# A change to a kernel

A Trainium2 kernel in Tile. Each change is traced through the code before it is run; then its result is given, and at the end why.

## The inputs

From the reference program:

~~~python
D_MODEL = 1024
BATCH = 1
SEQ = 512
DEPTH = 1
CHUNK = 64
D_MIX = D_MODEL
D_RNN = D_MIX // 2
RNN_BLOCKS = 8
RNN_BLOCK = D_RNN // RNN_BLOCKS
CONV_WIDTH = 4
RG_C = 8.0
N_HEADS = 8
HEAD_DIM = 64
D_ATTN = N_HEADS * HEAD_DIM
IDX_HEADS = 8
IDX_DIM = 64
TOPK_KEYS_MAX = 256
Q_BLOCK = 128
N_EXPERTS = 32
TOPK_EXPERTS = 4
D_FF = D_MODEL
SWIGLU_ALPHA = 1.702
SWIGLU_LIMIT = 7.0
MOE_BLOCK = 256
EPS = 1e-6
IN_SPLITS = [D_RNN, D_RNN, D_ATTN, D_ATTN, D_ATTN, IDX_HEADS * IDX_DIM, IDX_DIM, IDX_HEADS]
D_IN = sum(IN_SPLITS)
kernel_name = "hybrid_rglru_dsa_moe_adaln"
_drawn_inputs = setup_inputs
def setup_inputs(seed: int = 0) -> dict:
    key = jax.random.key(seed)
    ks = jax.random.split(key, 26)
    f32 = jnp.float32
    L = DEPTH
    def nrm(k, shape, scale):
        return jax.random.normal(k, shape, f32) * scale
    a_c = jax.random.uniform(ks[12], (L, D_RNN), f32, 0.81, 0.998)
    sig = a_c ** (1.0 / RG_C)
    return {
        "x": nrm(ks[0], (BATCH, SEQ, D_MODEL), 1.0),
        "c": nrm(ks[1], (BATCH, D_MODEL), 1.0),
        "w_ada": nrm(ks[2], (L, D_MODEL, 6 * D_MODEL), 0.5 * D_MODEL ** -0.5),
        "b_ada": nrm(ks[3], (L, 6 * D_MODEL), 0.02),
        "norm1_g": 1.0 + nrm(ks[4], (L, D_MODEL), 0.02),
        "w_in": nrm(ks[5], (L, D_MODEL, D_IN), D_MODEL ** -0.5),
        "conv_w": nrm(ks[6], (L, CONV_WIDTH, D_RNN), CONV_WIDTH ** -0.5),
        "conv_b": nrm(ks[7], (L, D_RNN), 0.02),
        "w_rg_a": nrm(ks[8], (L, RNN_BLOCKS, RNN_BLOCK, RNN_BLOCK), RNN_BLOCK ** -0.5),
        "b_rg_a": nrm(ks[9], (L, D_RNN), 0.02),
        "w_rg_x": nrm(ks[10], (L, RNN_BLOCKS, RNN_BLOCK, RNN_BLOCK), RNN_BLOCK ** -0.5),
        "b_rg_x": nrm(ks[11], (L, D_RNN), 0.02),
        "lru_lambda": jnp.log(sig) - jnp.log1p(-sig),
        "q_norm_g": 1.0 + nrm(ks[13], (L, HEAD_DIM), 0.02),
        "k_norm_g": 1.0 + nrm(ks[14], (L, HEAD_DIM), 0.02),
        "kidx_norm_g": 1.0 + nrm(ks[15], (L, IDX_DIM), 0.02),
        "rg_out_g": 1.0 + nrm(ks[16], (L, D_RNN), 0.02),
        "attn_out_g": 1.0 + nrm(ks[17], (L, D_ATTN), 0.02),
        "w_out": nrm(ks[18], (L, D_MIX, D_MODEL), D_MIX ** -0.5),
        "norm2_g": 1.0 + nrm(ks[19], (L, D_MODEL), 0.02),
        "w_router": nrm(ks[20], (L, D_MODEL, N_EXPERTS), D_MODEL ** -0.5),
        "b_router": nrm(ks[21], (L, N_EXPERTS), 0.01),
        "w1": nrm(ks[22], (L, N_EXPERTS, D_MODEL, 2 * D_FF), D_MODEL ** -0.5),
        "b1": nrm(ks[23], (L, N_EXPERTS, 2 * D_FF), 0.02),
        "w2": nrm(ks[24], (L, N_EXPERTS, D_FF, D_MODEL), D_FF ** -0.5),
        "b2": nrm(ks[25], (L, N_EXPERTS, D_MODEL), 0.02),
    }
def setup_inputs(seed=0):
    import zlib
    import numpy as np
    out = dict(_drawn_inputs(seed))
    spreads = {}
    factors = {'norm1_g': 3.487,
     'conv_b': 3.69,
     'b_rg_a': 8.0,
     'b_rg_x': 8.0,
     'q_norm_g': 8.0,
     'k_norm_g': 8.0,
     'kidx_norm_g': 4.812,
     'rg_out_g': 8.0,
     'attn_out_g': 8.0,
     'norm2_g': 3.954,
     'b_router': 7.618,
     'b1': 8.0,
     'b2': 43.744}
    for name, (base, spread) in spreads.items():
        noise = np.random.default_rng([zlib.crc32(name.encode()), seed]).standard_normal(out[name].shape)
        drawn = base * np.exp(spread * noise) if base else spread * noise
        out[name] = __import__('jax').numpy.asarray(drawn.astype(out[name].dtype))
    for name, factor in factors.items():
        out[name] = (out[name] * factor).astype(out[name].dtype)
    return out
~~~

## The kernel

This version passes the check below.

~~~python
from contextlib import ExitStack
import concourse.bass as bass
import concourse.tile as tile
from concourse import mybir
from concourse._compat import with_exitstack
F32 = mybir.dt.float32
F32R = mybir.dt.float32r
BF = mybir.dt.bfloat16
I32 = mybir.dt.int32
AF = mybir.ActivationFunctionType
OP = mybir.AluOpType
AX = mybir.AxisListType
PSUM = bass.MemoryType.PSUM
DRAM = bass.MemoryType.DRAM
S, D, H, HD, E, FF = 512, 1024, 8, 64, 32, 1024
NT = S // 128
KD = D // 128
EPS = 1e-6
NEG = -1.0e30
GONE = -3.0e38
LIMIT = 7.0
GLU_MAX = 6.9999532
CAP = 128
ARENA = 191
SLOT = 16
MAGIC = float(0x5F1FFFF9)
def at(ap, off, dims):
    return bass.AP(tensor=ap.tensor, offset=ap.offset + off, ap=dims)
@with_exitstack
def layer(ctx, tc, x, c, w_ada, b_ada, norm1_g, w_in, conv_w, conv_b, w_rg_a, b_rg_a, w_rg_x, b_rg_x,
          lru_lambda, q_norm_g, k_norm_g, kidx_norm_g, rg_out_g, attn_out_g, w_out, norm2_g,
          w_router, b_router, w1, b1, w2, b2, out, dbg=None):
    nc = tc.nc
    V, A, T, G = nc.vector, nc.scalar, nc.tensor, nc.gpsimd
    dbg = dbg or {}
    def dump(name, t):
        if name in dbg:
            nc.gpsimd.dma_start(dbg[name], t)
    const = ctx.enter_context(tc.tile_pool(name="const", bufs=1))
    dram = ctx.enter_context(tc.tile_pool(name="dram", bufs=1, space=DRAM))
    psp = ctx.enter_context(tc.tile_pool(name="psp", bufs=1, space=PSUM))
    base = (nc.sbuf_usable_end - ARENA * 1024) // 1024 * 1024
    views = {}
    h2_d = dram.tile([S, D], F32, name="h2_d")
    mod_d = dram.tile([4, D], F32, name="mod_d")
    out_rows = out[0]
    bk = [psp.tile([128, 512], F32, name=f"bank{i}") for i in range(8)]
    turn = {}
    def bank(*which):
        n = turn[which] = turn.get(which, -1) + 1
        return bk[which[n % len(which)]]
    def mem(kb, *shape, dt=F32):
        n = 1
        for d in shape:
            n *= d
        key = (kb, n, dt)
        if key not in views:
            assert kb * 1024 % 32 == 0 and kb * 1024 + n * (2 if dt == BF else 4) <= ARENA * 1024
            views[key] = nc.alloc_sbuf_tensor_at(f"mem{len(views)}", [128, n], dt, offset=base + int(kb * 1024)).ap()
        v = views[key]
        if len(shape) > 1:
            names = "abcd"[:len(shape)]
            v = v.rearrange(f"p ({' '.join(names)}) -> p {' '.join(names)}", **dict(zip(names, shape)))
        return v
    def pair(kb, blocks, n, per, src):
        step = per * n / 256
        raw = [mem(kb + step * j, per, n) for j in range(blocks // per)]
        for j, t in enumerate(raw):
            src(t, slice(j * per, j * per + per))
        return raw, [mem(kb + step * j, per, n, dt=F32R) for j in range(blocks // per)]
    R = [SLOT * i for i in range(7)]
    hh, hl = mem(R[5], KD, S, dt=F32R), mem(R[6], KD, S, dt=F32R)
    qiT = mem(R[3], H, S, dt=F32R)
    zq, zk = mem(R[3], NT, 512), mem(R[3] + 8, NT, 512)
    yR, yT = mem(R[4], 4, S), mem(R[4] + 8, 4, S)
    zv = mem(112, NT, 512)
    kiwi = mem(120, NT, HD + H)
    whi_at = (121.125, 131.375)
    wrt, cs32 = mem(139.375, KD, E), mem(140.375, KD, 32)
    xn = mem(141.625, NT, D)
    xr_gx = mem(141.625, 8, S + 3)
    xrp, gx = xr_gx[:, 0:4, :], xr_gx[:, 4:8, 0:S]
    kih, kil = mem(157.75, S, dt=F32R), mem(159.75, S, dt=F32R)
    score = [mem(161.75 + 2 * j, S) for j in range(2)]
    rls = [mem(165.75 + 2 * j, S) for j in range(2)]
    masks = mem(169.75, 1280)
    mask = [masks[:, 64 * i * (i + 1):64 * (i + 1) * (i + 2)] for i in range(NT)]
    kh = mem(141.625, H, S, dt=F32R)
    kl = mem(161.75, 4, S, dt=F32R)
    qT = mem(174.75, H, S, dt=F32R)
    Ps = [mem(121.125 + 2 * j, S) for j in range(4)]
    PTs = [mem(129.125 + 2 * j, 4, 128) for j in range(4)]
    part = mem(R[6], NT, D)
    g1r, A2r, sh2r, h2 = [mem(R[0] + 4 * j, D) for j in range(4)]
    sqB = mem(137.125, 4, 128)
    x2T = mem(157.75, KD, 128)
    jp = mem(187, 128, dt=I32)
    G.iota(jp, pattern=[[1, 128]], base=0, channel_multiplier=-1)
    ident = const.tile([128, 128], F32)
    V.tensor_scalar(ident, jp, 0.0, None, op0=OP.is_equal)
    later = const.tile([128, 128], BF)
    V.tensor_scalar(later, jp, 0.0, None, op0=OP.is_gt)
    onesb = const.tile([128, 128], BF)
    V.memset(onesb, 1.0)
    ones = const.tile([128, 1], F32)
    V.memset(ones, 1.0)
    slots = const.tile([128, 128], BF)
    G.iota(slots, pattern=[[1, 128]], base=0, channel_multiplier=0, allow_small_or_imprecise_dtypes=True)
    pcol = const.tile([128, 1], F32)
    G.iota(pcol, pattern=[[0, 1]], base=0, channel_multiplier=1, allow_small_or_imprecise_dtypes=True)
    fold = const.tile([128, E], F32)
    V.tensor_add(fold, ident[:, 0:32], ident[:, 32:64])
    V.tensor_add(fold, fold, ident[:, 64:96])
    V.tensor_add(fold, fold, ident[:, 96:128])
    g2r = const.tile([128, D], F32)
    def rstd_of(ss, n, name, t=None):
        if t is None:
            t = const.tile([128, 3, ss.shape[-1]], F32, name=name)
        v, y, q = t[:, 0], t[:, 1], t[:, 2]
        V.tensor_scalar(v, ss, 1.0 / n, EPS, op0=OP.mult, op1=OP.add)
        yi = y.bitcast(I32)
        V.tensor_scalar(yi, v.bitcast(I32), 1, None, op0=OP.logical_shift_right)
        V.tensor_scalar(yi, yi, -1.0, MAGIC, op0=OP.mult, op1=OP.add)
        for a, b in ((0.703952253, 0.703952253 * 2.38924456), (0.5, 1.5), (0.5, 1.5)):
            V.scalar_tensor_tensor(q, y, -a, v, op0=OP.mult, op1=OP.mult)
            V.tensor_mul(q, q, y)
            V.scalar_tensor_tensor(y, q, b, y, op0=OP.add, op1=OP.mult)
        return y
    def hilo(hi, lo, src, sub=None):
        A.copy(hi, src)
        (sub or V).tensor_sub(lo, src, hi)
    def mm3(p, ah, al, bh, bl, k, n):
        T.matmul(p, ah, bh, start=(k == 0), stop=False)
        T.matmul(p, al, bh, start=False, stop=False)
        T.matmul(p, ah, bl, start=False, stop=(k == n - 1))
    nc.sync.dma_start(xn, x[0].rearrange("(i p) d -> p i d", p=128))
    cc = const.tile([128, KD], F32)
    nc.scalar.dma_start(cc, at(c, 0, [[KD, 128], [1, KD]]))
    bcols = const.tile([128, 3, KD], F32)
    nc.scalar.dma_start(bcols[:, 0, :], at(b_ada, D, [[KD, 128], [1, KD]]))
    nc.scalar.dma_start(bcols[:, 1, :], at(b_ada, 0, [[KD, 128], [1, KD]]))
    nc.scalar.dma_start(bcols[:, 2, :], at(norm1_g, 0, [[KD, 128], [1, KD]]))
    wa_v = w_ada[0].rearrange("(p k) n -> p k n", k=KD)
    wi_v = w_in[0].rearrange("(p k) n -> p k n", k=KD)
    ada = [mem(R[3 + j], 4, D) for j in range(4)]
    def load_ada(v, k, n):
        t = ada[2 * (1 - v) + k // 4]
        nc.sync.dma_start(t[:, k % 4:k % 4 + n], wa_v[:, k:k + n, v * D:(v + 1) * D])
    load_ada(1, 0, 4)
    load_ada(1, 4, 4)
    load_ada(0, 0, 4)
    sv = mem(188, 128)[0:43]
    r0 = 0
    for src, n in ((conv_w, 16), (conv_b, 4), (b_rg_a, 4), (b_rg_x, 4), (lru_lambda, 4), (rg_out_g, 4), (attn_out_g, 4)):
        nc.scalar.dma_start(sv[r0:r0 + n, :], at(src, 0, [[128, n], [1, 128]]))
        r0 += n
    for src in (q_norm_g, k_norm_g, kidx_norm_g):
        nc.scalar.dma_start(sv[r0:r0 + 1, :], at(src, 0, [[0, 1], [0, 2], [1, 64]]))
        r0 += 1
    def load_vki(t, ks):
        nc.sync.dma_start(t[:, :, 0:256], wi_v[:, ks, 2304:2560])
        nc.sync.dma_start(t[:, :, 256:328], wi_v[:, ks, 3072:3144])
    def load_in(kb, c0, n=512):
        return pair(kb, KD, n, 2, lambda t, ks: nc.sync.dma_start(t, wi_v[:, ks, c0:c0 + n]))
    def part_of(t, a, b):
        return [v[:, :, a:b] for v in t[0]], [v[:, :, a:b] for v in t[1]]
    ss = const.tile([128, NT], F32)
    for i in range(NT):
        A.activation(mem(R[0] + 4 * i, D), xn[:, i, :], AF.Square, accum_out=ss[:, i:i + 1])
    w_vki = pair(R[2], KD, 328, 2, load_vki)
    for k in range(4, 8):
        load_ada(0, k, 1)
    w_qi = load_in(R[0], 2560)
    w_xr = load_in(R[1], 0)
    cs = const.tile([128, KD], F32)
    A.activation(cs, cc, AF.Tanh, scale=0.5)
    V.scalar_tensor_tensor(cs, cs, 1.0, cc, op0=OP.add, op1=OP.mult)
    V.tensor_scalar(cs32, cs[:, :, None].to_broadcast([128, KD, 32]), 0.5, None, op0=OP.mult)
    svt = const.tile([128, 43], F32)
    p0 = bank(7)
    T.transpose(p0[:, :43], sv, ident[:43, :43])
    V.tensor_copy(svt, p0[:, :43])
    V.tensor_scalar(svt[:, 20:28], svt[:, 20:28], 0.5, None, op0=OP.mult)
    cw = lambda j, b: svt[:, j * 4 + b:j * 4 + b + 1]
    cb = lambda b: svt[:, 16 + b:17 + b]
    bra = lambda b: svt[:, 20 + b:21 + b]
    brx = lambda b: svt[:, 24 + b:25 + b]
    grg = lambda b: svt[:, 32 + b:33 + b]
    gat = lambda b: svt[:, 36 + b:37 + b]
    gq, gk, gki = svt[:, 40:41], svt[:, 41:42], svt[:, 42:43]
    coef = const.tile([128, 4], F32)
    A.activation(coef, svt[:, 28:32], AF.Exp, scale=-1.0)
    A.activation(coef, coef, AF.Ln, bias=1.0)
    V.tensor_scalar(coef, coef, -4.0, None, op0=OP.mult)
    rs1 = rstd_of(ss, D, "rs1")
    for i in range(NT):
        V.tensor_scalar(xn[:, i, :], xn[:, i, :], rs1[:, i:i + 1], None, op0=OP.mult)
    pa = bank(6)
    for k in range(KD):
        for g in range(4):
            t = ada[2 * (g // 2) + k // 4][:, k % 4, :].rearrange("q (p j) -> q j p", j=KD)
            T.matmul(pa[32 * g:32 * g + 32, :], cs32[:, k, :], t[:, 4 * (g % 2):4 * (g % 2) + 4, :],
                     start=(k == 0), stop=(k == KD - 1))
    ada1 = mem(184.75, 512)
    V.tensor_copy(ada1, pa)
    pt = bank(7).rearrange("p (j m) -> p j m", j=4)
    for j in range(4):
        T.transpose(pt[:, j, :], ada1[:, j * 128:(j + 1) * 128], ident)
    A1 = const.tile([128, KD], F32)
    B1 = const.tile([128, KD], F32)
    for o, b, m in ((A1, 0, 0), (B1, 1, 64)):
        V.tensor_add(o.rearrange("p (g j) -> p g j", g=2), pt[:, :, m:m + 64:32].rearrange("p j g -> p g j"),
                     bcols[:, b, :].rearrange("p (g j) -> p g j", g=2))
    V.scalar_tensor_tensor(A1, A1, 1.0, bcols[:, 2, :], op0=OP.add, op1=OP.mult)
    for k in range(KD):
        p = bank(2, 3)
        for i in range(NT):
            T.transpose(p[:, i * 128:(i + 1) * 128], xn[:, i, k::KD], ident)
        h = mem(176.75 + 2 * (k % 4), S)
        V.tensor_scalar(h, p, A1[:, k:k + 1], B1[:, k:k + 1], op0=OP.mult, op1=OP.add)
        A.activation(hh[:, k, :], p, AF.Identity, scale=A1[:, k:k + 1], bias=B1[:, k:k + 1])
        (G if k % 2 else V).tensor_sub(hl[:, k, :], h, hh[:, k, :])
    npiece = [0]
    def split_in(raw, low, sub=None):
        npiece[0] += 1
        hi = mem(whi_at[(npiece[0] + 1) % 2], KD, raw[0].shape[2], dt=F32R)
        for q in range(4):
            hilo(hi[:, 2 * q:2 * q + 2], low[q], raw[q], sub)
        return hi, lambda k: low[k // 2][:, k % 2]
    def tok_piece(t, evac, sub=None):
        n = t[0][0].shape[2]
        hi, lo = split_in(*t, sub)
        for i in range(NT):
            p = bank(0, 1)
            sl = slice(i * 128, (i + 1) * 128)
            for k in range(KD):
                mm3(p[:, :n], hh[:, k, sl], hl[:, k, sl], hi[:, k, :], lo(k), k, KD)
            evac(i, p)
    def ch_piece(t, evac, b0, sub=None):
        hi, lo = split_in(*t, sub)
        for b in range(2):
            p = bank(0, 1)
            sl = slice(b * 128, (b + 1) * 128)
            for k in range(KD):
                mm3(p, hi[:, k, sl], lo(k)[:, sl], hh[:, k, :], hl[:, k, :], k, KD)
            evac(b0 + b, p)
    def halves(piece, t, evac, sub=None):
        for a in range(2):
            piece(part_of(t, 256 * a, 256 * a + 256), *evac(a), sub)
    def ev_vki(i, p):
        A.copy(zv[:, i, 256:512], p[:, 0:256])
        A.copy(kiwi[:, i, :], p[:, 256:328])
    def ev_tok(z, c0):
        return lambda i, p: A.copy(z[:, i, c0:c0 + 256], p[:, :256])
    def ev_qi(b, p):
        a, o = 2 * b, 2 * b + 1
        A.copy(qiT[0:64, a, :], p[0:64])
        V.tensor_sub(qiT[64:128, a, :], p[0:64], qiT[0:64, a, :])
        A.copy(qiT[64:128, o, :], p[64:128])
        V.tensor_sub(qiT[0:64, o, :], p[64:128], qiT[64:128, o, :])
    def ev_xr(b, p):
        A.copy(xrp[:, b, 3:], p)
    def ev_xg(b, p):
        A.activation(gx[:, b, :], p, AF.Gelu_apprx_tanh)
    hi, lo = split_in(*w_vki)
    ps = [bk[j] for j in (0, 1, 4, 5)]
    for k in range(KD):
        for i in range(NT):
            sl = slice(i * 128, (i + 1) * 128)
            mm3(ps[i][:, :328], hh[:, k, sl], hl[:, k, sl], hi[:, k, :], lo(k), k, KD)
    for i in range(NT):
        ev_vki(i, ps[i])
    halves(ch_piece, w_qi, lambda a: (ev_qi, 2 * a))
    ssk = const.tile([128, NT], F32)
    for i in range(NT):
        A.activation(rls[0][:, 0:HD], kiwi[:, i, 0:HD], AF.Square, accum_out=ssk[:, i:i + 1])
    rki = rstd_of(ssk, HD, "rki")
    p = bank(4, 5)
    for i in range(NT):
        kd = score[0].rearrange("p (i a d) -> p i a d", i=NT, a=2)[:, i]
        V.tensor_scalar(kd, kiwi[:, i, None, 0:HD].to_broadcast([128, 2, HD]), rki[:, i:i + 1], None, op0=OP.mult)
        T.transpose(p[:, i * 128:(i + 1) * 128], kd.rearrange("p a b -> p (a b)"), ident)
    A.activation(kih, p, AF.Copy, scale=gki)
    V.scalar_tensor_tensor(kil, p, gki, kih, op0=OP.mult, op1=OP.subtract)
    wis = const.tile([128, NT, H], F32)
    V.tensor_scalar(wis, kiwi[:, :, HD:], float(8 ** -0.5), None, op0=OP.mult)
    rl_n = [0]
    def scores(i):
        n = 128 * (i + 1)
        sc = score[i % 2]
        for h in range(H):
            p = bank(2, 3)
            q = qiT[:, h, i * 128:(i + 1) * 128]
            T.matmul(p[:, :n], q, kih[:, :n], start=True, stop=False)
            T.matmul(p[:, :n], q, kil[:, :n], start=False, stop=True)
            rl_n[0] += 1
            rl = rls[rl_n[0] % 2]
            A.activation(rl[:, :n], p[:, :n], AF.Relu, scale=float(HD ** -0.5))
            if h == 0:
                V.tensor_scalar(sc[:, :n], rl[:, :n], wis[:, i, 0:1], None, op0=OP.mult)
            else:
                V.scalar_tensor_tensor(sc[:, :n], rl[:, :n], wis[:, i, h:h + 1], sc[:, :n], op0=OP.mult, op1=OP.add)
        V.memset(sc[0:64, n - 64:n], NEG)
    m8s = [const.tile([128, 8], F32, name=f"m8{j}") for j in range(2)]
    def select(i):
        n = 128 * (i + 1)
        sc = score[i % 2]
        for r in range(16):
            m8 = m8s[r % 2]
            V.max(m8, sc[:, :n])
            V.match_replace(sc[:, :n], m8, sc[:, :n], GONE)
        V.tensor_scalar(mask[i], sc[:, :n], 0.5 * GONE, NEG, op0=OP.is_gt, op1=OP.mult)
    V.memset(mask[0], 0.0)
    V.memset(mask[0][0:64, 64:128], NEG)
    bd = mem(R[4] + 8, 2, 4, 128)
    def load_bd():
        G.memset(bd, 0.0)
        for g, w in enumerate((w_rg_a, w_rg_x)):
            for s in range(2):
                nc.scalar.dma_start(bd[s * 64:(s + 1) * 64, g, :, s * 64:(s + 1) * 64],
                                    w[0, s::2].rearrange("b i j -> i b j"))
    def rg_in(b):
        o = 174.75 + 8 * (b % 2)
        u, m, a2, ti = [mem(o + 2 * j, S) for j in range(4)]
        a = xrp[:, b, 3:]
        A.activation(u, xrp[:, b, 0:S], AF.Identity, scale=cw(0, b), bias=cb(b))
        for j in range(1, 4):
            V.scalar_tensor_tensor(u, xrp[:, b, j:j + S], cw(j, b), u, op0=OP.mult, op1=OP.add)
        for g, bias, t in ((0, bra(b), m), (1, brx(b), ti)):
            p = bank(7)
            T.matmul(p, bd[:, g, b, :], u, start=True, stop=True)
            A.activation(t, p, AF.Tanh, scale=0.5, bias=bias)
        A.activation(a, m, AF.Exp, scale=coef[:, b:b + 1], bias=coef[:, b:b + 1])
        A.activation(m, m, AF.Tanh, scale=coef[:, b:b + 1], bias=coef[:, b:b + 1])
        A.activation(a2, a, AF.Square)
        V.scalar_tensor_tensor(m, a2, 1.0, m, op0=OP.add, op1=OP.mult)
        V.scalar_tensor_tensor(u, ti, 1.0, u, op0=OP.add, op1=OP.mult)
    def rg_out(b):
        o = 174.75 + 8 * (b % 2)
        u, m = mem(o, S), mem(o + 2, S)
        G.tensor_mul(u, u, m)
        V.tensor_tensor_scan(m, xrp[:, b, 3:], u, 0.0, OP.mult, OP.add)
        V.tensor_mul(yR[:, b, :], gx[:, b, :], m)
    def rg(b0):
        for b in (b0, b0 + 1):
            rg_in(b)
        for b in (b0, b0 + 1):
            m = mem(174.75 + 8 * (b % 2) + 2, S)
            A.activation(m, m, AF.Sqrt, scale=-0.25)
        for b in (b0, b0 + 1):
            rg_out(b)
    scores(1)
    select(1)
    brt = const.tile([128, E], F32)
    nc.scalar.dma_start(brt, at(b_router, 0, [[0, 128], [1, E]]))
    nc.scalar.dma_start(wrt, w_router[0].rearrange("(p k) e -> p k e", k=KD))
    b1h = const.tile([128, FF], F32R)
    b1f = mem(174.75, FF)
    for q in range(2):
        for s in range(2):
            nc.scalar.dma_start(b1f[64 * q + 32 * s:64 * q + 32 * s + 32], b1[0, :, q * FF:(q + 1) * FF])
    b1o = b1f.rearrange("p (f two) -> p f two", two=2)[:, :, 1]
    V.tensor_scalar(b1o, b1o, 1.0, None, op0=OP.add)
    A.copy(b1h, b1f)
    for q in range(2):
        s = slice(64 * q + 32, 64 * q + 64)
        V.tensor_sub(b1h[s], b1f[s], b1h[s])
    G.memset(xrp[:, :, 0:3], 0.0)
    load_bd()
    w_xg = load_in(R[2], 512)
    halves(ch_piece, w_xr, lambda a: (ev_xr, 2 * a), G)
    scores(2)
    select(2)
    w_k = load_in(R[0], 1536)
    halves(ch_piece, w_xg, lambda a: (ev_xg, 2 * a), G)
    scores(3)
    select(3)
    dump("gx", gx)
    dump("xr", xrp)
    rg(0)
    rg(2)
    dump("yR", yR)
    w_q = load_in(R[1], 1024)
    halves(tok_piece, w_k, lambda a: (ev_tok(zk, 256 * a),), G)
    w_v = load_in(R[2], 2048, 256)
    halves(tok_piece, w_q, lambda a: (ev_tok(zq, 256 * a),), V)
    tok_piece(w_v, ev_tok(zv, 0), V)
    wo_v = w_out[0].rearrange("(b p) n -> p b n", p=128)
    wo = [pair(R[a], 4, D, 1, lambda t, bs, a=a: nc.sync.dma_start(t, wo_v[:, 4 * a + bs.start:4 * a + bs.stop]))
          for a in range(2)]
    def norm_heads(z, name, kb):
        sa = const.tile([128, NT * H], F32, name="sa" + name)
        for i in range(NT):
            sq = Ps[i].rearrange("p (h d) -> p h d", h=H)
            A.activation(sq, z[:, i].rearrange("p (h d) -> p h d", h=H), AF.Square)
            V.reduce_sum(sa[:, i * H:(i + 1) * H], sq, axis=AX.X)
        return rstd_of(sa, HD, name, mem(kb, 3, NT * H)).rearrange("p (i h) -> p i h", i=NT)
    def prep_k(pr, r):
        k2 = mem(R[4] + 8 + 4 * (pr % 2), NT, 2, 2, HD)
        for i in range(NT):
            z = zk[:, i, pr * 128:(pr + 1) * 128].rearrange("p (h d) -> p h d", h=2)
            (G if i == 3 else V).tensor_mul(k2[:, i], z[:, :, None, :].to_broadcast([128, 2, 2, HD]),
                         r[:, i, 2 * pr:2 * pr + 2, None, None].to_broadcast([128, 2, 2, HD]))
        for s in range(2):
            a = slice(64 * s, 64 * s + 64)
            p = bank(4, 5)
            for i in range(NT):
                T.transpose(p[:, i * 128:(i + 1) * 128], k2[:, i, s].rearrange("p a d -> p (a d)"), ident)
            A.activation(kh[:, 2 * pr + s, :], p, AF.Copy, scale=gk)
            V.scalar_tensor_tensor(kl[a, pr, :], p[a], gk[a], kh[a, 2 * pr + s, :], op0=OP.mult, op1=OP.subtract)
    def prep_q(pr):
        p = bank(4, 5)
        for i in range(NT):
            T.transpose(p[:, i * 128:(i + 1) * 128], zq[:, i, pr * 128:(pr + 1) * 128], ident)
        for s in range(2):
            a, b = slice(64 * s, 64 * s + 64), slice(64 - 64 * s, 128 - 64 * s)
            h = 2 * pr + s
            A.activation(qT[a, h, :], p[a], AF.Copy, scale=gq[a])
            V.scalar_tensor_tensor(qT[b, h, :], p[a], gq[a], qT[a, h, :], op0=OP.mult, op1=OP.subtract)
    rk = norm_heads(zk, "k", 157.75)
    for pr in range(4):
        prep_k(pr, rk)
    rq = norm_heads(zq, "q", 159.25)
    for i in range(NT):
        z = zq[:, i].rearrange("p (h d) -> p h d", h=H)
        (G if i == 3 else V).tensor_mul(z, z, rq[:, i, :, None].to_broadcast([128, H, HD]))
    for pr in range(4):
        prep_q(pr)
    natt = [0]
    def attend(i):
        n = 128 * (i + 1)
        ts = slice(i * 128, (i + 1) * 128)
        po = bank(6)
        for h in range(H):
            pr, s = h // 2, h % 2
            a = slice(64 * s, 64 * s + 64)
            p = bank(2, 3)
            T.matmul(p[:, :n], qT[:, h, ts], kh[:, h, :n], start=True, stop=False)
            T.matmul(p[:, :n], qT[a, h, ts], kl[a, pr, :n], start=False, stop=True)
            natt[0] += 1
            P, PT = Ps[natt[0] % 4], PTs[natt[0] % 4]
            st = const.tile([128, 3], F32, name="st", tag="st", bufs=4)
            V.tensor_tensor_reduce(P[:, :n], p[:, :n], mask[i], -float(HD ** -0.5), 3.0e38,
                                   OP.add, OP.min, st[:, 0:1])
            A.activation(P[:, :n], P[:, :n], AF.Exp, scale=-1.0, bias=st[:, 0:1], accum_out=st[:, 1:2])
            V.reciprocal(st[:, 2:3], st[:, 1:2])
            V.tensor_scalar(P[:, :n], P[:, :n], st[:, 2:3], None, op0=OP.mult)
            pp = bank(4, 5)
            for j in range(i + 1):
                T.transpose(pp[:, j * 128:(j + 1) * 128], P[:, j * 128:(j + 1) * 128], ident)
            A.copy(PT[:, 0:i + 1, :], pp[:, :n].rearrange("p (j q) -> p j q", j=i + 1))
            for j in range(i + 1):
                T.matmul(po[a, pr * 128:(pr + 1) * 128], zv[:, j, h * HD:(h + 1) * HD], PT[:, j, :],
                         start=(j == 0), stop=(j == i))
        A.copy(yT[:, :, ts], po.rearrange("p (r q) -> p r q", r=4))
    nld = [0]
    def modulate(st):
        va, vb = ((2, 4), (3, 5))[st]
        brow, rowf, n2row = [mem(R[5] + 10 + 2 * j, 512) for j in range(3)]
        for u, v in enumerate((va, vb)):
            nc.sync.dma_start(brow[64 * u:64 * u + 64, :], at(b_ada, v * D, [[512, 2], [0, 32], [1, 512]]))
        if st == 0:
            nc.sync.dma_start(n2row[64:128, :], at(norm2_g, 0, [[512, 2], [0, 32], [1, 512]]))
        p = bank(7)
        for k in range(KD):
            for g in range(4):
                v = (va, vb)[g // 2]
                nld[0] += 1
                t = mem(R[5] + 2 * (nld[0] % 5), 512)
                nc.sync.dma_start(t, wa_v[:, k, v * D + 512 * (g % 2):v * D + 512 * (g % 2) + 512])
                T.matmul(p[32 * g:32 * g + 32, :], cs32[:, k, :], t, start=(k == 0), stop=(k == KD - 1))
        V.tensor_add(rowf, p, brow)
        if st == 0:
            V.scalar_tensor_tensor(rowf[64:128, :], rowf[64:128, :], 1.0, n2row[64:128, :], op0=OP.add, op1=OP.mult)
        nc.sync.dma_start(mod_d[2 * st:2 * st + 2, :].rearrange("v (h n) -> (v h) n", h=2), rowf[0:128:32, :])
    def split_out(a, kb, g):
        raw, low = wo[a]
        hi = mem(kb, 4, D, dt=F32R)
        for b in range(4):
            A.activation(hi[:, b], raw[b][:, 0], AF.Copy, scale=g(b))
            V.scalar_tensor_tensor(low[b][:, 0], raw[b][:, 0], g(b), hi[:, b], op0=OP.mult, op1=OP.subtract)
        return hi, [v[:, 0] for v in low]
    def token_sums(p, sq, i):
        for b in range(4):
            T.matmul(p, sq[:, b, i * 128:(i + 1) * 128], ones, start=(b == 0), stop=(b == 3))
    ssA = const.tile([128, NT], F32)
    mh, ml = mem(R[3], 4, S, dt=F32R), mem(R[3] + 8, 4, S, dt=F32R)
    def rg_half():
        p = bank(7)
        sq = mem(R[6], 4, S)
        for b in range(4):
            A.activation(sq[:, b], yR[:, b], AF.Square)
        for i in range(NT):
            token_sums(p[:, i:i + 1], sq, i)
        V.tensor_copy(ssA, p[:, 0:NT])
        r = rstd_of(ssA, 512, "rA")
        for b in range(4):
            hilo(mh[:, b], ml[:, b], yR[:, b])
        wh, wl = split_out(0, R[2], grg)
        return r, wh, wl
    def rg_out_tile(i, r, wh, wl):
        for n in range(2):
            p = bank(0, 1)
            ns = slice(n * 512, (n + 1) * 512)
            for b in range(4):
                sl = slice(i * 128, (i + 1) * 128)
                mm3(p, mh[:, b, sl], ml[:, b, sl], wh[:, b, ns], wl[b][:, ns], b, 4)
            A.activation(part[:, i, ns], p, AF.Copy, scale=r[:, i:i + 1])
    def rows_of(st):
        for t, v in (((g1r, 0), (A2r, 1)), ((sh2r, 2), (g2r, 3)))[st]:
            nc.sync.dma_start(t, at(mod_d, v * D, [[0, 128], [1, D]]))
    def with_x(i):
        xt = mem(R[3] + 4 * (i % 2), D)
        nc.sync.dma_start(xt, x[0, i * 128:(i + 1) * 128, :])
        G.tensor_mul(part[:, i], part[:, i], g1r)
        G.tensor_add(part[:, i], part[:, i], xt)
    selb = const.tile([128, NT, E], BF)
    gts = const.tile([128, NT, E], F32)
    c0 = const.tile([128, E], F32)
    def router_weights():
        cols = const.tile([128, 2, KD], F32, name="cols2")
        for j in range(2):
            nc.sync.dma_start(cols[:, j, :], at(mod_d, (1 + j) * D, [[KD, 128], [1, KD]]))
        p = bank(7)
        for k in range(KD):
            T.matmul(p[:, :E], cols[:, 1, k:k + 1].to_broadcast([128, 128]), wrt[:, k, :], start=(k == 0), stop=(k == KD - 1))
        V.tensor_add(c0, p[:, :E], brt)
        V.tensor_mul(wrt, wrt, cols[:, 0, :, None].to_broadcast([128, KD, E]))
    def attn_out_tile(i, wh, wl):
        y = yT[:, :, i * 128:(i + 1) * 128]
        A.activation(sqB, y, AF.Square)
        p = bank(7)
        token_sums(p[:, 0:1], sqB, 0)
        r = rstd_of(p[:, 0:1], 512, f"rB{i}")
        bh, bl = [mem(R[4] + 4 * (i % 2) + 2 * j, 4, 128, dt=F32R) for j in range(2)]
        hilo(bh, bl, y)
        o = part[:, i]
        for n in range(2):
            p = bank(0, 1)
            ns = slice(n * 512, (n + 1) * 512)
            for b in range(4):
                mm3(p, bh[:, b], bl[:, b], wh[:, b, ns], wl[b][:, ns], b, 4)
            V.scalar_tensor_tensor(h2[:, ns], p, r, g1r[:, ns], op0=OP.mult, op1=OP.mult)
            V.tensor_add(o[:, ns], o[:, ns], h2[:, ns])
        for q in range(2):
            p = bank(4, 5)
            for k in range(4):
                T.transpose(p[:, k * 128:(k + 1) * 128], o[:, 4 * q + k::KD], ident)
            (A.copy if q else V.tensor_copy)(x2T[:, 4 * q:4 * q + 4, :], p.rearrange("p (k t) -> p k t", k=4))
        ss2 = const.tile([128, 1], F32, name=f"ss2_{i}")
        A.activation(h2, o, AF.Square, accum_out=ss2)
        p = bank(7)
        for k in range(KD):
            T.matmul(p[:, :E], x2T[:, k, :], wrt[:, k, :], start=(k == 0), stop=(k == KD - 1))
        r = rstd_of(ss2, D, f"r2{i}")
        lg = const.tile([128, E], F32, name="lgr", tag="lgr", bufs=2)
        V.scalar_tensor_tensor(lg, p[:, :E], r, c0, op0=OP.mult, op1=OP.add)
        if "logits" in dbg:
            nc.gpsimd.dma_start(dbg["logits"][i * 128:(i + 1) * 128, :], lg)
        m8 = const.tile([128, 8], F32, name="m8r", tag="m8r", bufs=2)
        V.max(m8, lg)
        st = const.tile([128, 8], F32, name="str", tag="str", bufs=2)
        V.tensor_scalar(st[:, 0:1], m8[:, 0:1], -1.0, None, op0=OP.mult)
        A.activation(st[:, 4:8], m8[:, 0:4], AF.Exp, bias=st[:, 0:1], accum_out=st[:, 1:2])
        V.memset(m8[:, 4:8], 3.0e38)
        mr = const.tile([128, E], F32, name="mr", tag="mr", bufs=2)
        V.match_replace(mr, m8, lg, GONE)
        V.tensor_scalar(selb[:, i, :], mr, 0.5 * GONE, None, op0=OP.is_lt)
        V.reciprocal(st[:, 2:3], st[:, 1:2])
        A.activation(lg, lg, AF.Exp, bias=st[:, 0:1])
        V.scalar_tensor_tensor(gts[:, i, :], lg, st[:, 2:3], selb[:, i, :], op0=OP.mult, op1=OP.mult)
        V.scalar_tensor_tensor(h2, o, r, A2r, op0=OP.mult, op1=OP.mult)
        V.tensor_add(h2, h2, sh2r)
        nc.sync.dma_start(h2_d[i * 128:(i + 1) * 128, :], h2)
    half_a = rg_half()
    attend(0)
    modulate(0)
    attend(1)
    modulate(1)
    router_weights()
    for i in range(NT):
        rg_out_tile(i, *half_a)
    rows_of(0)
    rows_of(1)
    half_b = split_out(1, R[5], gat)
    for i in range(NT):
        with_x(i)
    attend(2)
    attn_out_tile(0, *half_b)
    attn_out_tile(1, *half_b)
    attend(3)
    attn_out_tile(2, *half_b)
    attn_out_tile(3, *half_b)
    dump("yT", yT)
    pos = const.tile([128, NT, E], F32)
    pay = const.tile([128, NT, E, 5], BF)
    for i in range(NT):
        G.memset(pay[:, i, :, 0], float(i))
        G.tensor_copy(pay[:, i, :, 1], pcol.to_broadcast([128, E]))
    pp = bank(2, 3)
    for i in range(NT):
        for j in range(i):
            T.matmul(pp[:, i * E:(i + 1) * E], onesb, selb[:, j, :], start=(j == 0), stop=False)
        T.matmul(pp[:, i * E:(i + 1) * E], later, selb[:, i, :], start=(i == 0), stop=True)
    for j in range(NT):
        T.matmul(pp[:, NT * E:NT * E + E], onesb, selb[:, j, :], start=(j == 0), stop=(j == NT - 1))
    cnt = const.tile([128, E], F32)
    V.tensor_copy(cnt, pp[:, NT * E:NT * E + E])
    un = mem(142, NT, E)
    ps_ = mem(142.5, NT, E)
    V.tensor_copy(ps_, pp[:, :NT * E].rearrange("p (i e) -> p i e", i=NT))
    for i in range(NT):
        V.tensor_scalar(un[:, i, :], cnt, pcol, float(128 * i), op0=OP.add, op1=OP.add)
    V.tensor_sub(un, un, ps_)
    V.tensor_sub(ps_, ps_, un)
    V.tensor_mul(ps_, ps_, selb)
    V.tensor_add(pos, ps_, un)
    rem = mem(143, NT, E)
    V.tensor_copy(pay[:, :, :, 2], gts)
    V.tensor_sub(rem, gts, pay[:, :, :, 2])
    V.tensor_copy(pay[:, :, :, 3], rem)
    V.tensor_sub(rem, rem, pay[:, :, :, 3])
    V.tensor_copy(pay[:, :, :, 4], rem)
    dump("gts", gts)
    dump("pos", pos)
    idx_all = const.tile([128, E], I32)
    gate_all = const.tile([128, E], F32)
    xg = mem(112, D)
    ah, al = mem(116, KD, CAP, dt=F32R), mem(120, KD, CAP, dt=F32R)
    xhl = [(mem(124 + 8 * j, KD, CAP, dt=F32R), mem(128 + 8 * j, KD, CAP, dt=F32R)) for j in range(2)]
    act, lin = mem(140, FF), mem(144, FF)
    hib = [mem(148 + 8 * j, 2 * FF, dt=F32R) for j in range(4)]
    ys = [mem(183 + 4 * j, D) for j in range(2)]
    nhi = [0]
    nslot = [0]
    def hi_buf():
        nhi[0] += 1
        return hib[nhi[0] % 4]
    order = (2, 3, 1, 5, 4, 0, 6)
    def wslot(blocks, n, per, src):
        nslot[0] += 1
        return pair(R[order[(nslot[0] - 1) % 7]], blocks, n, per, lambda t, ks: nc.sync.dma_start(t, src(ks)))
    def route(e0, n, place=None, load=None):
        place = place or (lambda i, e: pos[:, i, e:e + 1])
        load = load or (lambda i, e: pay[:, i, e, :])
        p = bank(4, 5)
        for e in range(e0, e0 + n):
            oh = mem(181 + e % 2, NT, CAP, dt=BF)
            for i in range(NT):
                V.tensor_scalar(oh[:, i, :], slots, place(i, e), None, op0=OP.is_equal)
            for i in range(NT):
                T.matmul(p[:, (e - e0) * 8:(e - e0) * 8 + 5], oh[:, i, :], load(i, e),
                         start=(i == 0), stop=(i == NT - 1))
        v = const.tile([128, 8, 5], F32, name="rtv", tag="rtv", bufs=2)
        V.tensor_copy(v[:, :n], p[:, :8 * n].rearrange("p (n c) -> p n c", c=8)[:, :, 0:5])
        V.scalar_tensor_tensor(idx_all[:, e0:e0 + n], v[:, :n, 0], 128.0, v[:, :n, 1], op0=OP.mult, op1=OP.add)
        V.tensor_add(v[:, :n, 2], v[:, :n, 2], v[:, :n, 3])
        V.tensor_add(gate_all[:, e0:e0 + n], v[:, :n, 2], v[:, :n, 4])
    def gather(e):
        G.indirect_dma_start(out=xg, out_offset=None, in_=h2_d,
                             in_offset=bass.IndirectOffsetOnAxis(ap=idx_all[:, e:e + 1], axis=0))
    def turn_x(e):
        xh, xl = xhl[e % 2]
        for q in range(2):
            p = bank(4, 5).rearrange("p (k t) -> p k t", k=4)
            for k in range(4):
                T.transpose(p[:, k, :], xg[:, 4 * q + k::KD], ident)
            hilo(xh[:, 4 * q:4 * q + 4], xl[:, 4 * q:4 * q + 4], p)
    w1_v = w1[0].rearrange("e (p k) n -> e p k n", k=KD)
    w2_v = w2[0].rearrange("e (p k) n -> e p k n", k=KD)
    def pick(e, q, sel):
        V.tensor_add(sel, ident[:, 64 * q + e:64 * q + e + 1].to_broadcast([128, CAP]),
                     ident[:, 64 * q + 32 + e:64 * q + 33 + e].to_broadcast([128, CAP]))
    def up(e, pick=pick, src=lambda e: w1_v[e]):
        xh, xl = xhl[e % 2]
        pu = bk[0:4]
        for q in range(2):
            sel = mem(180 + 0.5 * q, CAP, dt=F32R)
            pick(e, q, sel)
            for n in range(2):
                T.matmul(pu[2 * q + n], sel, b1h[:, n * 512:(n + 1) * 512], start=True, stop=False)
        for q in range(4):
            raw, low = wslot(2, 2 * FF, 1, lambda ks: src(e)[:, 2 * q + ks.start:2 * q + ks.stop, :])
            for j in range(2):
                k = 2 * q + j
                hi, lo = hi_buf(), low[j][:, 0]
                A.copy(hi, raw[j][:, 0])
                if k in (2, 6):
                    G.tensor_sub(lo, raw[j][:, 0], hi)
                else:
                    V.tensor_sub(lo, raw[j][:, 0], hi)
                for n in range(4):
                    T.matmul(pu[n], xh[:, k, :], hi[:, n * 512:(n + 1) * 512], start=False, stop=False)
                for n in range(4):
                    T.matmul(pu[n], xl[:, k, :], hi[:, n * 512:(n + 1) * 512], start=False, stop=False)
                for n in range(4):
                    T.matmul(pu[n], xh[:, k, :], lo[:, n * 512:(n + 1) * 512], start=False, stop=(k == KD - 1))
        for n in range(4):
            u = pu[n].rearrange("p (f two) -> p f two", two=2)
            sl = slice(n * 256, (n + 1) * 256)
            A.activation(act[:, sl], u[:, :, 0], AF.Gelu_apprx_sigmoid)
            V.tensor_scalar(lin[:, sl], u[:, :, 1], LIMIT + 1.0, 1.0 - LIMIT, op0=OP.min, op1=OP.max)
        V.scalar_tensor_tensor(act, act, GLU_MAX, lin, op0=OP.min, op1=OP.mult)
    def turn_act(e):
        for q in range(2):
            p = bank(4, 5).rearrange("p (k t) -> p k t", k=4)
            for k in range(4):
                T.transpose(p[:, k, :], act[:, 4 * q + k::KD], ident)
            hilo(ah[:, 4 * q:4 * q + 4], al[:, 4 * q:4 * q + 4], p)
    def down(e, src=lambda e: w2_v[e]):
        py = bk[6:8]
        for q in range(2):
            raw, low = wslot(4, D, 2, lambda ks: src(e)[:, 4 * q + ks.start:4 * q + ks.stop, :])
            for j in range(2):
                r, lo = [v[j].rearrange("p m n -> p (m n)") for v in (raw, low)]
                hi = hi_buf()
                A.copy(hi, r)
                V.tensor_sub(lo, r, hi)
                for m in range(2):
                    k = 4 * q + 2 * j + m
                    sl = [slice(m * D + n * 512, m * D + (n + 1) * 512) for n in range(2)]
                    for n in range(2):
                        T.matmul(py[n], ah[:, k, :], hi[:, sl[n]], start=(k == 0), stop=False)
                    for n in range(2):
                        T.matmul(py[n], al[:, k, :], hi[:, sl[n]], start=False, stop=False)
                    for n in range(2):
                        T.matmul(py[n], ah[:, k, :], lo[:, sl[n]], start=False, stop=(k == KD - 1))
        y = ys[e % 2]
        for n in range(2):
            sl = slice(n * 512, (n + 1) * 512)
            A.activation(y[:, sl], py[n], AF.Copy, scale=gate_all[:, e:e + 1])
        G.tensor_mul(y, y, g2r)
        G.indirect_dma_start(out=out_rows, out_offset=bass.IndirectOffsetOnAxis(ap=idx_all[:, e:e + 1], axis=0),
                             in_=y, in_offset=None, compute_op=OP.add)
    route(0, 4)
    gather(0)
    turn_x(0)
    gather(1)
    b2t = mem(187, D)
    nc.scalar.dma_start(b2t[0:E], b2[0])
    for i in range(NT):
        p = bank(4, 5)
        T.transpose(p[:E, :128], gts[:, i, :], ident)
        gT = mem(144 + 0.5 * (i % 2), 128)[0:E]
        V.tensor_copy(gT, p[:E, :128])
        for n in range(2):
            q = bank(6, 7)
            T.matmul(q, gT, b2t[0:E, n * 512:(n + 1) * 512], start=True, stop=True)
            o = part[:, i, n * 512:(n + 1) * 512]
            tmp = mem(183 + 2 * n, 512)
            V.tensor_mul(tmp, q, g2r[:, n * 512:(n + 1) * 512])
            V.tensor_add(o, o, tmp)
        G.dma_start(out_rows[i * 128:(i + 1) * 128, :], part[:, i, :])
    for e in range(E):
        if e % 4 == 2 and e + 2 < E:
            route(e + 2, 4)
        up(e)
        if e + 1 < E:
            turn_x(e + 1)
        if e + 2 < E:
            gather(e + 2)
        if e:
            down(e - 1)
        turn_act(e)
    down(E - 1)
    nb = const.tile([128, E], F32)
    upto = const.tile([128, E], F32)
    wk = mem(112, E)
    ones_e = mem(112.25, E)
    V.memset(ones_e, 1.0)
    V.tensor_scalar(nb, cnt, float(CAP), None, op0=OP.is_gt)
    for j in range(2, S // CAP):
        V.tensor_scalar(wk, cnt, float(j * CAP), None, op0=OP.is_gt)
        V.tensor_add(nb, nb, wk)
    V.tensor_tensor_scan(upto, ones_e, nb, 0.0, OP.mult, OP.add)
    more = const.tile([128, 1], I32)
    V.tensor_copy(more, upto[:, E - 1:E])
    now = const.tile([128, 1], F32)
    V.memset(now, 0.0)
    half = const.tile([128, 2], F32)
    V.memset(half, 0.0)
    V.memset(half[0:64, 0:1], 1.0)
    V.memset(half[64:128, 1:2], 1.0)
    blocks = nc.values_load(more[0:1, 0:1], min_val=0, max_val=S * 4 // (CAP + 1))
    with tc.For_i(0, blocks, 1):
        col = const.tile([128, 4], F32)
        ei = const.tile([128, 1], I32)
        hot = mem(112.5, E)
        V.tensor_scalar(wk, upto, now, None, op0=OP.is_le)
        V.reduce_sum(col[:, 0:1], wk, axis=AX.X)
        V.tensor_mul(wk, wk, nb)
        V.reduce_sum(col[:, 1:2], wk, axis=AX.X)
        V.tensor_sub(col[:, 2:3], col[:, 1:2], now)
        V.tensor_scalar(col[:, 2:3], col[:, 2:3], -1.0, float(CAP), op0=OP.add, op1=OP.mult)
        V.tensor_scalar(now, now, 1.0, None, op0=OP.add)
        V.tensor_copy(ei, col[:, 0:1])
        V.tensor_scalar(hot, slots[:, 0:E], col[:, 0:1], None, op0=OP.is_equal)
        V.tensor_mul(wk, hot, fold)
        V.reduce_sum(col[:, 3:4], wk, axis=AX.X)
        posE = mem(113, NT)
        payE = mem(113.5, NT, 5, dt=BF)
        for i in range(NT):
            V.tensor_mul(wk, hot, pos[:, i, :])
            V.reduce_sum(posE[:, i:i + 1], wk, axis=AX.X)
            for m in range(5):
                V.tensor_mul(wk, hot, pay[:, i, :, m])
                V.reduce_sum(col[:, 1:2], wk, axis=AX.X)
                V.tensor_copy(payE[:, i, m:m + 1], col[:, 1:2])
        V.tensor_scalar(posE, posE, col[:, 2:3], None, op0=OP.add)
        ev = nc.values_load(ei[0:1, 0:1], engines=[mybir.EngineType.SP], min_val=0, max_val=E - 1)
        def pick_e(e, q, sel):
            V.tensor_scalar(col[:, 1:2], half[:, q:q + 1], col[:, 3:4], None, op0=OP.mult)
            V.tensor_copy(sel, col[:, 1:2].to_broadcast([128, CAP]))
        route(0, 1, lambda i, e: posE[:, i:i + 1], lambda i, e: payE[:, i, :])
        gather(0)
        turn_x(0)
        up(0, pick_e, lambda e: w1[0, bass.ds(ev, 1)].rearrange("e (p k) n -> p (e k) n", k=KD))
        turn_act(0)
        down(0, lambda e: w2[0, bass.ds(ev, 1)].rearrange("e (p k) n -> p (e k) n", k=KD))
_INS = ['x', 'c', 'w_ada', 'b_ada', 'norm1_g', 'w_in', 'conv_w', 'conv_b', 'w_rg_a', 'b_rg_a', 'w_rg_x', 'b_rg_x',
        'lru_lambda', 'q_norm_g', 'k_norm_g', 'kidx_norm_g', 'rg_out_g', 'attn_out_g', 'w_out', 'norm2_g',
        'w_router', 'b_router', 'w1', 'b1', 'w2', 'b2']
def kernel(**inputs):
    import numpy as np
    import concourse.bacc as bacc
    from concourse.bass_utils import run_bass_kernel_spmd
    nc = bacc.Bacc("TRN2", target_bir_lowering=False, num_devices=1)
    arrays, args = {}, []
    for name in _INS:
        a = np.ascontiguousarray(inputs[name])
        arrays[f"in_{name}_dram"] = a
        args.append(nc.dram_tensor(f"in_{name}_dram", a.shape, mybir.dt.from_np(a.dtype), kind="ExternalInput").ap())
    args.append(nc.dram_tensor("out_0_dram", (1, S, D), F32, kind="ExternalOutput").ap())
    with tile.TileContext(nc) as tc:
        layer(tc, *args)
    r = run_bass_kernel_spmd(nc, [arrays], core_ids=[0])
    return r.results[0]["out_0_dram"]
~~~

## The check

Each version is built for the chip and then run in the instruction-level simulator with its race detector on. The run must end, and the outputs must be finite and agree with the reference within bounds. A version can fail by a data race, a semaphore race, a deadlock, NaN or inf, wrong values, a read of memory that it has not written, or a refusal by the build. The simulator fills memory that was never written with NaN and refuses most reads of bytes that still belong to an earlier tile. Tile gives a tile its slot at its first write; tiles of one tag take their slots in the order in which the code first writes them, while other ready work may be reordered; a deadlock over slots is found when the kernel is built.

## Change 1, to the kernel above

~~~diff
--- before.py
+++ after.py
@@ -81,7 +81,7 @@
     xr_gx = mem(141.625, 8, S + 3)
     xrp, gx = xr_gx[:, 0:4, :], xr_gx[:, 4:8, 0:S]
     kih, kil = mem(157.75, S, dt=F32R), mem(159.75, S, dt=F32R)
-    score = [mem(161.75 + 2 * j, S) for j in range(2)]
+    kds = mem(161.75, S)
     rls = [mem(165.75 + 2 * j, S) for j in range(2)]
     masks = mem(169.75, 1280)
     mask = [masks[:, 64 * i * (i + 1):64 * (i + 1) * (i + 2)] for i in range(NT)]
@@ -277,7 +277,7 @@
     rki = rstd_of(ssk, HD, "rki")
     p = bank(4, 5)
     for i in range(NT):
-        kd = score[0].rearrange("p (i a d) -> p i a d", i=NT, a=2)[:, i]
+        kd = kds.rearrange("p (i a d) -> p i a d", i=NT, a=2)[:, i]
         V.tensor_scalar(kd, kiwi[:, i, None, 0:HD].to_broadcast([128, 2, HD]), rki[:, i:i + 1], None, op0=OP.mult)
         T.transpose(p[:, i * 128:(i + 1) * 128], kd.rearrange("p a b -> p (a b)"), ident)
     A.activation(kih, p, AF.Copy, scale=gki)
@@ -287,7 +287,7 @@
     rl_n = [0]
     def scores(i):
         n = 128 * (i + 1)
-        sc = score[i % 2]
+        sc = mask[i]
         for h in range(H):
             p = bank(2, 3)
             q = qiT[:, h, i * 128:(i + 1) * 128]
@@ -301,15 +301,13 @@
             else:
                 V.scalar_tensor_tensor(sc[:, :n], rl[:, :n], wis[:, i, h:h + 1], sc[:, :n], op0=OP.mult, op1=OP.add)
         V.memset(sc[0:64, n - 64:n], NEG)
-    m8s = [const.tile([128, 8], F32, name=f"m8{j}") for j in range(2)]
-    def select(i):
-        n = 128 * (i + 1)
-        sc = score[i % 2]
-        for r in range(16):
-            m8 = m8s[r % 2]
-            V.max(m8, sc[:, :n])
-            V.match_replace(sc[:, :n], m8, sc[:, :n], GONE)
-        V.tensor_scalar(mask[i], sc[:, :n], 0.5 * GONE, NEG, op0=OP.is_gt, op1=OP.mult)
+    m8s = [[const.tile([128, 8], F32, name=f"m8{i}{j}") for j in range(2)] for i in range(NT)]
+    def select(i, r):
+        sc, m8 = mask[i], m8s[i][r % 2]
+        V.max(m8, sc)
+        V.match_replace(sc, m8, sc, GONE)
+        if r == 15:
+            V.tensor_scalar(sc, sc, 0.5 * GONE, NEG, op0=OP.is_gt, op1=OP.mult)
     V.memset(mask[0], 0.0)
     V.memset(mask[0][0:64, 64:128], NEG)
     bd = mem(R[4] + 8, 2, 4, 128)
@@ -349,8 +347,11 @@
             A.activation(m, m, AF.Sqrt, scale=-0.25)
         for b in (b0, b0 + 1):
             rg_out(b)
-    scores(1)
-    select(1)
+    for i in range(1, NT):
+        scores(i)
+    for r in range(16):
+        for i in range(1, NT):
+            select(i, r)
     brt = const.tile([128, E], F32)
     nc.scalar.dma_start(brt, at(b_router, 0, [[0, 128], [1, E]]))
     nc.scalar.dma_start(wrt, w_router[0].rearrange("(p k) e -> p k e", k=KD))
@@ -369,12 +370,8 @@
     load_bd()
     w_xg = load_in(R[2], 512)
     halves(ch_piece, w_xr, lambda a: (ev_xr, 2 * a), G)
-    scores(2)
-    select(2)
     w_k = load_in(R[0], 1536)
     halves(ch_piece, w_xg, lambda a: (ev_xg, 2 * a), G)
-    scores(3)
-    select(3)
     dump("gx", gx)
     dump("xr", xrp)
     rg(0)
@@ -388,10 +385,10 @@
     wo_v = w_out[0].rearrange("(b p) n -> p b n", p=128)
     wo = [pair(R[a], 4, D, 1, lambda t, bs, a=a: nc.sync.dma_start(t, wo_v[:, 4 * a + bs.start:4 * a + bs.stop]))
           for a in range(2)]
-    def norm_heads(z, name, kb):
+    def norm_heads(z, name, kb, tmp):
         sa = const.tile([128, NT * H], F32, name="sa" + name)
         for i in range(NT):
-            sq = Ps[i].rearrange("p (h d) -> p h d", h=H)
+            sq = tmp[i % 2].rearrange("p (h d) -> p h d", h=H)
             A.activation(sq, z[:, i].rearrange("p (h d) -> p h d", h=H), AF.Square)
             V.reduce_sum(sa[:, i * H:(i + 1) * H], sq, axis=AX.X)
         return rstd_of(sa, HD, name, mem(kb, 3, NT * H)).rearrange("p (i h) -> p i h", i=NT)
@@ -417,10 +414,10 @@
             h = 2 * pr + s
             A.activation(qT[a, h, :], p[a], AF.Copy, scale=gq[a])
             V.scalar_tensor_tensor(qT[b, h, :], p[a], gq[a], qT[a, h, :], op0=OP.mult, op1=OP.subtract)
-    rk = norm_heads(zk, "k", 157.75)
+    rk = norm_heads(zk, "k", 157.75, rls)
     for pr in range(4):
         prep_k(pr, rk)
-    rq = norm_heads(zq, "q", 159.25)
+    rq = norm_heads(zq, "q", 159.25, [mem(174.75 + 2 * j, S) for j in range(2)])
     for i in range(NT):
         z = zq[:, i].rearrange("p (h d) -> p h d", h=H)
         (G if i == 3 else V).tensor_mul(z, z, rq[:, i, :, None].to_broadcast([128, H, HD]))
@@ -444,7 +441,7 @@
                                    OP.add, OP.min, st[:, 0:1])
             A.activation(P[:, :n], P[:, :n], AF.Exp, scale=-1.0, bias=st[:, 0:1], accum_out=st[:, 1:2])
             V.reciprocal(st[:, 2:3], st[:, 1:2])
-            V.tensor_scalar(P[:, :n], P[:, :n], st[:, 2:3], None, op0=OP.mult)
+            (V if h % 2 else G).tensor_scalar(P[:, :n], P[:, :n], st[:, 2:3], None, op0=OP.mult)
             pp = bank(4, 5)
             for j in range(i + 1):
                 T.transpose(pp[:, j * 128:(j + 1) * 128], P[:, j * 128:(j + 1) * 128], ident)
@@ -572,10 +569,11 @@
         V.scalar_tensor_tensor(h2, o, r, A2r, op0=OP.mult, op1=OP.mult)
         V.tensor_add(h2, h2, sh2r)
         nc.sync.dma_start(h2_d[i * 128:(i + 1) * 128, :], h2)
+    attend(0)
     half_a = rg_half()
-    attend(0)
+    for i in range(1, NT):
+        attend(i)
     modulate(0)
-    attend(1)
     modulate(1)
     router_weights()
     for i in range(NT):
@@ -585,12 +583,8 @@
     half_b = split_out(1, R[5], gat)
     for i in range(NT):
         with_x(i)
-    attend(2)
-    attn_out_tile(0, *half_b)
-    attn_out_tile(1, *half_b)
-    attend(3)
-    attn_out_tile(2, *half_b)
-    attn_out_tile(3, *half_b)
+    for i in range(NT):
+        attn_out_tile(i, *half_b)
     dump("yT", yT)
     pos = const.tile([128, NT, E], F32)
     pay = const.tile([128, NT, E, 5], BF)
~~~

### Trace

1. Hunks in order.
 - `score` is replaced by `kds = mem(161.75, S)`.
 - `kd` is now a slice of `kds`.
 - `scores(i)` accumulates in `mask[i]`, inside `masks` at 169.75 KiB.
 - `m8s` grows from 2 to 8 const tiles. `select(i, r)` does one round and, at r = 15, a threshold in place.
 - `scores(1..3)` run together before the rounds, which interleave i. The later calls are removed.
 - `norm_heads` takes `tmp`: `rls` for k, 174.75/176.75 KiB for q.
 - In `attend`, the normalisation of `P` goes to GpSimd for even h.
 - `attend(0)` precedes `rg_half`; `attend(1..3)` precede `modulate(0)`; the four `attn_out_tile` calls follow together.

2. Do the mask slices fit the scores? `mask[i]` spans `64*i*(i+1)` to `64*(i+1)*(i+2)`: 0:128, 128:384, 384:768, 768:1280. Their widths are 128, 256, 384 and 512, exactly n = 128(i+1). The slices are disjoint, and the last ends at 1280 floats, 5 KiB, so `masks` covers 169.75 to 174.75. `sc[:, :n]` is the whole slice, and `n - 64:n` is its tail. Shapes hold.

3. Who else occupies 169.75 to 174.75 while scores live there? `rls` ends at 169.75. `b1f` (4 KiB), the `rg_in` temporaries and `qT` start at 174.75. `kl` ends at 169.75. The normalising temporaries `h` start at 176.75. `hib[2]` (164 to 172) and `hib[3]` (172 to 180) are first written in the expert phase, after the last mask read in `attend(3)`, and Tile orders that write after those reads. The scores therefore survive through the rounds and the attention. Closed.

4. Is every score byte written before it is read? At h = 0, `V.tensor_scalar(sc[:, :n], rl[:, :n], ...)` writes all n columns; h = 1..7 read and rewrite them; then the memset sets rows 0:64 of the last 64 columns to -1e30. `mask[0]` gets no scores and keeps its two memsets, unchanged. `select` starts at i = 1, so it never touches `mask[0]`.

5. Selection by hand, i = 1. Round 0: `V.max(m8, sc)` takes 8 maxima into m810 and `match_replace` sets them to -3e38. Round 1 uses m811; round 15 uses m811, then thresholds. For each i that is still 16 rounds of 8, 128 keys. Rows 0:64 have 192 visible keys, so -1e30 entries are not exhausted into. Between rounds of i = 1 come those of i = 2 and i = 3, on other columns and other `m8s` tiles, so no value is shared. A middle trip, r = 7, i = 2, reads columns 384:768 and m821 only.

6. Does the threshold in place spoil its own source? `V.tensor_scalar(sc, sc, 0.5 * GONE, NEG, ...)` has identical source and destination addresses. The Trainium skill's page on VectorE perf modes warns of partial overlap, where port 1 writes elements that port 0 still needs. With identical patterns each port writes only the positions that it has itself read. Selected entries give 0; all others, -1e30 included, give -1e30, as before.

7. Space for `m8s`. Six more 32-byte tiles add 192 bytes per partition. Const slots in bytes:
 - ident, later, onesb, ones, slots, pcol, fold, g2r: 5568.
 - cc, bcols, ss, cs, svt, coef, rs1, A1, B1, ssk, rki, wis: 768, making 6336.
 - eight m8: 256, 6592. brt, b1h, the two sa, st x 4: 128+4096+256+128, 11200.
 - ssA, rA, selb, gts, c0, cols2: 1056, 12256. rB, ss2, r2: 384, 12640.
 - lgr, m8r, str, mr: 640, 13280. pos, pay, cnt: 1920, 15200. idx, gate, rtv: 576, 15776.
 - nb, upto, more, now, half, col, ei: 416, 16192.
 With the skill's 208 KiB usable size, 17 KiB = 17408 bytes lie below `base`. That leaves 1216 bytes, if nothing else is reserved below. The exact usable limits are not printed, but an extra 192 bytes is small. Tiles m800 and m801 are never written, so by the slot rule they take no slot and nobody waits for them.

8. `kds` holds 512 floats at 161.75, the former `score[0]` range. Each `kd` slice is written by `V.tensor_scalar` before its transpose. Nothing later reads `kds`; `kl` overwrites it in `prep_k`, ordered after the transposes.

9. `rls` as scratch for k: the trips i = 0..3 use rls[0], [1], [0], [1], each written in full by the Square and read by `reduce_sum`. Trip 2 rewrites rls[0] only after trip 0's read, a WAR that Tile tracks. `kl` (161.75 to 169.75) covers both, but its first write is in `prep_k`, whose input needs `rk`, which needs all four sums. Closed by that data chain.

10. Scratch for q at 174.75 and 176.75. These were the `u` and `m` of `rg`; `rg_out` has read them earlier in program order. `qT` (174.75 to 190.75) is first written in `prep_q`, after zq is scaled by `rq`, hence after the sums. `kh` ends at 157.625 and `rq` sits at 159.25, so neither is struck.

11. Is the new GpSimd operation legal? `P` is `Ps[...]`, SBUF at 121.125 to 129.125, and `st[:, 2:3]` is a const SBUF tile. No PSUM operand: `p` is read only by VectorE's `tensor_tensor_reduce`. The skill forbids GpSimd PSUM, and a per-partition fp32 multiply is ordinary elementwise work. Producers are ScalarE's Exp and VectorE's reciprocal, the consumer is the TensorE transpose; Tile puts a wait on each. Port sharing with VectorE costs time only.

12. Can `st` with `bufs=4` deadlock now? The fifth head needs the release of one of the first four, which needs one multiply, on GpSimd for even h and on VectorE for odd h. That multiply depends on Exp and reciprocal of the same head, never on a later `st`. GpSimd work needing later results (`with_x`) is written later. No cycle.

13. Attention moved. `attend` reads qT, kh, kl, zv, masks and writes Ps, PTs (129.125 to 137.125), yT (72 to 80). Work now after it: `rg_half` writes 96 to 104, 48 to 64, 32 to 48 and 0 to 16; `modulate` 80 to 96; `router_weights` rewrites `wrt` at 139.375 to 140.375; `part` 96 to 112; rows 0 to 16; the second `split_out` 80 to 96 and 16 to 32; `with_x` 48 to 56. None meets an attention operand. Earlier users of 72 to 80, `ada[1]`, `bd` and `k2`, are read before `attend(0)`. `attn_out_tile` writes 64 to 72, sqB 137.125 to 139.125, x2T 157.75 to 161.75; yT is intact for all four tiles.

14. PSUM. `attend` uses banks 2 to 6; `rg_half`, `modulate` and the router use bank 7; projections use 0 and 1. In bank 6, heads of one parity share two quadrants, with a start flag per head. Its clear touches bits, not data, and the earlier head's group of at most four matmuls is finished in written order, so sums stay. The copy to yT precedes the next attend's writes. The 24 score matmul pairs still alternate banks 2 and 3, each evacuated by Relu.

15. Weighing: no step leads to a fault. The riskiest new access is accumulating scores for all three blocks inside `masks` long before attention; it is closed by `mask[i]` having disjoint slices of exactly n columns and by no other tensor in 169.75 to 174.75 until `hib`. Remaining doubt lies in the const space margin and the builder's acceptance of the GpSimd `tensor_scalar`. The forecast is a pass.

Verdict before the run: it passes the check (chance of passing: 90 in 100).

### Result

The version passed the check.

## Why change 1 passed

A near version read memory that it had not written, or went out of bounds:

~~~text
RuntimeError: Attempt to read data for sbuf tensor mem20_93 (id: 26) accessed memory that's potentially conflicting with
  - mem16_89 (line 59, id: 22)
~~~

From that version to this one:

~~~diff
--- before.py
+++ after.py
@@ -386,8 +386,8 @@
     wo = [pair(R[a], 4, D, 1, lambda t, bs, a=a: nc.sync.dma_start(t, wo_v[:, 4 * a + bs.start:4 * a + bs.stop]))
           for a in range(2)]
-    def norm_heads(z, name, kb):
+    def norm_heads(z, name, kb, tmp):
         sa = const.tile([128, NT * H], F32, name="sa" + name)
         for i in range(NT):
-            sq = rls[i % 2].rearrange("p (h d) -> p h d", h=H)
+            sq = tmp[i % 2].rearrange("p (h d) -> p h d", h=H)
             A.activation(sq, z[:, i].rearrange("p (h d) -> p h d", h=H), AF.Square)
             V.reduce_sum(sa[:, i * H:(i + 1) * H], sq, axis=AX.X)
@@ -415,8 +415,8 @@
             A.activation(qT[a, h, :], p[a], AF.Copy, scale=gq[a])
             V.scalar_tensor_tensor(qT[b, h, :], p[a], gq[a], qT[a, h, :], op0=OP.mult, op1=OP.subtract)
-    rk = norm_heads(zk, "k", 157.75)
+    rk = norm_heads(zk, "k", 157.75, rls)
     for pr in range(4):
         prep_k(pr, rk)
-    rq = norm_heads(zq, "q", 159.25)
+    rq = norm_heads(zq, "q", 159.25, [mem(174.75 + 2 * j, S) for j in range(2)])
     for i in range(NT):
         z = zq[:, i].rearrange("p (h d) -> p h d", h=H)
~~~

The easiest place to break is the scratch that `norm_heads` now takes. `rls` lies at 165.75 to 169.75 KiB, inside `kl` (161.75 to 169.75): `rls[0]` is exactly the bytes of `kl[:, 2]`, and `rls[1]` those of `kl[:, 3]`. For k this is safe, because `prep_k` writes `kl` only after `rk`, which needs all four sums.

The q norms come after `prep_k`, when `kl` is live until `attend` reads it in `T.matmul(p[:, :n], qT[a, h, ts], kl[a, pr, :n], ...)`. The line that keeps it right is `rq = norm_heads(zq, "q", 159.25, [mem(174.75 + 2 * j, S) for j in range(2)])`. Those bytes belong to `qT`, first written in `prep_q`, which follows the scaling by `rq`. The `rg` temporaries there are already spent.

The near version used `rls[i % 2]` for both calls. Counting new views in `mem`, with `kds` as one view, gives mem16 = `rls[0]` and mem20 = `kl`. So the refused read is of `kl` over bytes that the q squares had taken. The matching numbers make this firm, though the instruction is not named. The deciding rule comes from the check: the simulator refuses most reads of bytes that another tensor has since taken. Before the change `Ps[i]` at 121.125 to 129.125 kept both norms off `kl`.

On a chip. No chip run of this version is shown, and a pass in the simulator leaves that open.

The trace in hindsight. The forecast was right. Steps 9 and 10 decided it: step 9 has `kl` covering both `rls` buffers and written first in `prep_k`, and step 10 puts the q scratch under `qT` before its first write. Neither says that `rls` would have been fatal for q.

The pass settles the two doubts of step 15, the const space and the build's acceptance of `tensor_scalar` on GpSimd. The room below `base` in step 7 was an assumption about unprinted limits.

To carry over. When a scratch buffer at a fixed address is handed to a helper called more than once, check each call site against whatever overlapping tensor is live at that moment: `rls` is free before `prep_k` and holds `kl` after it.
